# A change to a kernel

A Trainium2 kernel in raw Bass. Each change is traced through the code before it is run; then its result is given, and at the end why.

## The inputs

From the reference program:

~~~python
D_MODEL = 1024
BATCH = 1
SEQ = 512
DEPTH = 1
DEC_BATCH = 8
DEC_SEQ = 1
PAST_LEN = 4096
PAGE_SIZE = 128
PLE_DIM = 256
A_WIDTH = D_MODEL
A_GROUPS = 8
A_GROUP_DIM = A_WIDTH // A_GROUPS
A_CHUNK = 128
GLA_HEADS = 4
GLA_DK = D_MODEL // 2 // GLA_HEADS
GLA_DV = D_MODEL // GLA_HEADS
GLA_RANK = 16
GLA_TAU = 16.0
GLA_CHUNK = 16
PEER_HEADS = 8
PEER_NKEYS = 128
PEER_N = PEER_NKEYS * PEER_NKEYS
PEER_DKEY = 256
PEER_TOPK = 16
PEER_BLOCK = 128
DEEPNORM_ALPHA = (2.0 * DEPTH) ** 0.25
DEEPNORM_BETA = (8.0 * DEPTH) ** -0.25
LN_EPS = 1e-5
IN_SIZES = (A_WIDTH, A_WIDTH, GLA_HEADS * GLA_DK, GLA_HEADS * GLA_DK, GLA_HEADS * GLA_DV, GLA_HEADS * GLA_DV, GLA_RANK, D_MODEL, D_MODEL)
IN_COLS = sum(IN_SIZES)
kernel_name = 'hybrid_gmlp_gla_peer_decoder_step'
_drawn_inputs = setup_inputs
def setup_inputs(seed: int = 0) -> dict:
    key = jax.random.key(seed)
    ks = jax.random.split(key, 32)
    def nrm(k, shape, scale):
        return jax.random.normal(k, shape, jnp.float32) * scale
    return {
        'x_prompt': nrm(ks[0], (BATCH, SEQ, D_MODEL), 1.0),
        'x_sample': nrm(ks[1], (DEC_BATCH, DEC_SEQ, D_MODEL), 1.0),
        'state_gla': nrm(ks[2], (DEPTH, DEC_BATCH, GLA_HEADS, GLA_DK, GLA_DV), 0.5),
        'p_prompt': nrm(ks[3], (DEPTH, BATCH, SEQ, PLE_DIM), 1.0),
        'p_sample': nrm(ks[4], (DEPTH, DEC_BATCH, DEC_SEQ, PLE_DIM), 1.0),
        'w_in': nrm(ks[5], (DEPTH, D_MODEL, IN_COLS), D_MODEL ** -0.5),
        'w_s': nrm(ks[6], (DEPTH, A_GROUPS, A_CHUNK, A_CHUNK), A_CHUNK ** -0.5),
        'b_s': 1.0 + nrm(ks[7], (DEPTH, A_GROUPS, A_CHUNK), 0.1),
        'ln_v_g': 1.0 + nrm(ks[8], (DEPTH, A_WIDTH), 0.05),
        'ln_v_b': nrm(ks[9], (DEPTH, A_WIDTH), 0.02),
        'w_gk': nrm(ks[10], (DEPTH, GLA_RANK, GLA_HEADS * GLA_DK), GLA_RANK ** -0.5),
        'b_gk': nrm(ks[11], (DEPTH, GLA_HEADS * GLA_DK), 0.1),
        'gla_norm_g': 1.0 + nrm(ks[12], (DEPTH, GLA_DV), 0.05),
        'w_br_a': nrm(ks[13], (DEPTH, A_WIDTH, D_MODEL), A_WIDTH ** -0.5),
        'w_br_b': nrm(ks[14], (DEPTH, GLA_HEADS * GLA_DV, D_MODEL), (GLA_HEADS * GLA_DV) ** -0.5),
        'w_o': nrm(ks[15], (DEPTH, D_MODEL, D_MODEL), DEEPNORM_BETA * D_MODEL ** -0.5),
        'ln1_g': 1.0 + nrm(ks[16], (DEPTH, D_MODEL), 0.05),
        'ln1_b': nrm(ks[17], (DEPTH, D_MODEL), 0.02),
        'peer_wq': nrm(ks[18], (DEPTH, D_MODEL, PEER_HEADS * PEER_DKEY), D_MODEL ** -0.5),
        'peer_keys': nrm(ks[19], (DEPTH, PEER_HEADS, 2, PEER_NKEYS, PEER_DKEY // 2), (PEER_DKEY // 2) ** -0.5),
        'peer_u': nrm(ks[20], (DEPTH, PEER_N, D_MODEL), D_MODEL ** -0.5),
        'peer_v': nrm(ks[21], (DEPTH, PEER_N, D_MODEL), DEEPNORM_BETA),
        'ln2_g': 1.0 + nrm(ks[22], (DEPTH, D_MODEL), 0.05),
        'ln2_b': nrm(ks[23], (DEPTH, D_MODEL), 0.02),
        'w_pe': nrm(ks[24], (DEPTH, PLE_DIM, D_MODEL), PLE_DIM ** -0.5),
        'w_pg': nrm(ks[25], (DEPTH, D_MODEL, D_MODEL), D_MODEL ** -0.5),
    }
def setup_inputs(seed=0):
    import zlib
    import numpy as np
    out = dict(_drawn_inputs(seed))
    spreads = {}
    factors = {'ln_v_b': 2.857, 'ln2_b': 3.224}
    for name, (base, spread) in spreads.items():
        noise = np.random.default_rng([zlib.crc32(name.encode()), seed]).standard_normal(out[name].shape)
        drawn = base * np.exp(spread * noise) if base else spread * noise
        out[name] = __import__('jax').numpy.asarray(drawn.astype(out[name].dtype))
    for name, factor in factors.items():
        out[name] = (out[name] * factor).astype(out[name].dtype)
    return out
~~~

## The kernel

This version passes the check below. Parts that the changes do not touch are left out, as marked.

~~~python
import math
from contextlib import ExitStack
import concourse.bass as bass
from concourse import mybir
F32 = mybir.dt.float32
U32 = mybir.dt.uint32
ALU = mybir.AluOpType
ACT = mybir.ActivationFunctionType
AX = mybir.AxisListType
D = 1024
T, S = 512, 8
N = T + S
NT = T // 128
HALF = N // 2
KC = D // 128
G = 8
H, DK, DV, RANK = 4, 128, 256, 16
PH, NK, TOPK = 8, 128, 16
SLOTS = PH * TOPK
# ... lines 20 to 23 left out
BLOCKS = ["q0", "k0", "v0", "v1", "va0", "va1", "ua0", "ua1", "r0", "r1",
          "ga0", "ga1", "gb0", "gb1", "bra0", "bra1", "brb0", "brb1"]
RING = 3
ROUTE_PARTS = 7
LEAD = 2
# ... lines 29 to 34 stand in the diff
    return slice(128 * j, 128 * j + rows(j))
def jobs():
    out = [(None, "low", 0)]
    for i, b in enumerate(BLOCKS):
# ... lines 39 to 45 left out
JOBS = jobs()
# ... lines 47 to 50 left out
def decoder_step(nc, x_all, x_t, state, p_t, w_blk, w_gkl, w_gk, b_gk, ws_t, ws0, b_s, lnv_g, lnv_b, gn_g,
                 w_o, ln1_g, ln1_b, w_q, keys_t, u_tab, v_tab, ln2_g, ln2_b, w_pe, w_pg,
                 y_all, st_p, st_s, cv_p, cv_s):
    with ExitStack() as ctx:
        def sem(name):
            return ctx.enter_context(nc.semaphore(name))
        def tensor(name, shape, dt=F32):
            return ctx.enter_context(nc.sbuf_tensor(name, shape, dt))
        WORDS = 52288
        arena = tensor("arena", [128, WORDS])
        def at(off, *shape):
            n = math.prod(shape)
            assert off + n <= WORDS, (off, n)
            v = arena[:, off:off + n]
            if len(shape) == 2:
                v = v.rearrange("p (a b) -> p a b", a=shape[0])
            if len(shape) == 3:
                v = v.rearrange("p (a b c) -> p a b c", a=shape[0], b=shape[1])
            return v
        BW, TW = KC * 512, KC * N
        O_ACT = RING * BW
        O_V = O_ACT + 4 * TW
        O_TMP = O_V + 2 * (NT + 1) * D
# ... lines 74 to 90 left out
        oN = at(place[0] - 2 * H * 128, H, DV)
# ... lines 92 to 94 left out
        bsrow = thin[0:1, 0:G * 128]
        kpad = take(S, 128)
        dg = kpad[0:S, 0, 0:G * S].rearrange("p (a b) -> p a b", a=G)
        bs0 = kpad[0:1, 1, 0:G * S].rearrange("p (a b) -> p a b", a=G)
# ... lines 99 to 105 stand in the diff
        o = O_V + TW + (NT + 1) * D
        qN, qT, pT = at(o, 2, NK), at(o + 256, 2, 128), at(o + 512, 2, 128)
        assert o + 768 <= O_TMP
        ubuf = [at(O_TMP + D * i, D) for i in range(UB)]
# ... lines 110 to 116 stand in the diff
        cand = take(TOPK * TOPK)
        idxf, gatesS = take(SLOTS)[0:S], take(SLOTS)[0:S]
        diag = [take(128) for _ in range(DB)]
        ident = tensor("ident", [128, 128])
        idx = tensor("idx", [128, AHEAD, TOPK], U32)
        gates = tensor("gates", [128, AHEAD, TOPK])
# ... lines 123 to 131 left out
        bn, mv = tensor("bn", [128, 2, 6]), tensor("mv", [128, 2, 2])
        sd, rstd = tensor("sd", [128, 4]), tensor("rstd", [128, 4])
# ... lines 134 to 140 left out
        idxT = tensor("idxT", [SLOTS, S], U32)
        gateT, hS, aS = (tensor(n, [SLOTS, S]) for n in ("gateT", "hS", "aS"))
        wpad = tensor("wpad", [SLOTS, S, S])
        PJ = ctx.enter_context(nc.psum_tensor("PJ", [128, 2, 2, 512], F32))
        X = [ctx.enter_context(nc.psum_tensor(f"X{i}", [128, 1024], F32)) for i in range(2)]
        Y = PJ[:, 0, :, :]
        W = PJ[:, 1, :, :]
        RQ, RT = X[1][:, 0:512], X[1][:, 512:1024]
        xt_in, small_in, row_in, cvx, x_in = (sem(n) for n in ("xt_in", "small_in", "row_in", "cvx", "x_in"))
        blk_in = [sem(f"blk_in{i}") for i in range(RING)]
        const_ok, cst_v = sem("const_ok"), sem("cst_v")
        pj_done, pj_act, pj_dve = sem("pj_done"), sem("pj_act"), sem("pj_dve")
        act_chain, dve_chain, pool_chain = sem("act_chain"), sem("dve_chain"), sem("pool_chain")
        soft_part, log_ok, mid_ok, e_ok, qk_ok = (sem(n) for n in ("soft_part", "log_ok", "mid_ok", "e_ok", "qk_ok"))
        var_ok, sd_ok, vn_ok = sem("var_ok"), sem("sd_ok"), sem("vn_ok")
        z_done, ya_ok = sem("z_done"), sem("ya_ok")
        att_done, att_ok, knat_ok, o_done, kv_done, s_ok = (sem(n) for n in (
            "att_done", "att_ok", "knat_ok", "o_done", "kv_done", "s_ok"))
        ss_ok, orms_ok, on_ok, ot_done, yb_ok = (sem(n) for n in ("ss_ok", "orms_ok", "on_ok", "ot_done", "yb_ok"))
        s0_in = [sem("s0_in0"), sem("s0_in1")]
        kpad_ok, outer_done, s0_new, os_done = (sem(n) for n in ("kpad_ok", "outer_done", "s0_new", "os_done"))
        cv_out, stp_out = sem("cv_out"), sem("stp_out")
        s0_out = [sem("s0_out0"), sem("s0_out1")]
        wo_in, ln1_in, keys_in, wpg_in, wpe_in, ln2_in = (sem(n) for n in (
            "wo_in", "ln1_in", "keys_in", "wpg_in", "wpe_in", "ln2_in"))
        xr_in = [sem(f"xr_in{j}") for j in range(NT + 1)]
        wq_in = [sem(f"wq_in{i}") for i in range(4)]
        pt_in = sem("pt_in")
        w_done, x1_ok, tr_done, x1t_ok = (sem(n) for n in ("w_done", "x1_ok", "tr_done", "x1t_ok"))
        q_done, rq_read, qn_ok, qt_done, qt_ok, s_done, route_ok, exp_in, exp_ok = (sem(n) for n in (
            "q_done", "rq_read", "qn_ok", "qt_done", "qt_ok", "s_done", "route_ok", "exp_in", "exp_ok"))
        u_in = [sem(f"u_in{i}") for i in range(UB)]
        v_in = [sem(f"v_in{i}") for i in range(VB)]
        u_used, h_ok, w_ok, diag_ok, v_used, y_done = (sem(n) for n in (
            "u_used", "h_ok", "w_ok", "diag_ok", "v_used", "y_done"))
# ... lines 176 to 246 stand in the diff
            sp.dma_start(xT, x_t).then_inc(xt_in, 16)
            sp.dma_start(wgk, w_gk).then_inc(small_in, 16)
            sp.dma_start(bgk[:, :], b_gk).then_inc(small_in, 16)
            def load_block(i):
# ... lines 251 to 256 left out
            sp.dma_start(lnvg, lnv_g.partition_broadcast(128)).then_inc(row_in, 16)
            sp.dma_start(lnvb, lnv_b.partition_broadcast(128)).then_inc(row_in, 16)
            sp.dma_start(w00[:, :], ws0.partition_broadcast(S)).then_inc(row_in, 16)
# ... lines 260 to 288 left out
            sp.dma_start(ln1g, ln1_g.partition_broadcast(128)).then_inc(ln1_in, 16)
# ... lines 290 to 294 left out
            sp.wait_ge(pj_dve, len(JOBS) - BEFORE_BRANCH)
            sp.dma_start(ln1b, ln1_b.partition_broadcast(128)).then_inc(ln1_in, 16)
            for j in range(NT + 1):
# ... lines 298 to 314 stand in the diff
        @block.gpsimd
        def _(pool):
            pool.memset(ident[:, :], 0.0).then_inc(pool_chain, 1)
# ... lines 318 to 320 left out
            pool.memset(wpad[:, :, :], 0.0).then_inc(const_ok, 1)
            pool.iota(iotau[:, :], pattern=[[1, TOPK]], base=0, channel_multiplier=0).then_inc(pool_chain, 1)
            pool.wait_ge(pool_chain, 3)
            pool.tensor_copy(iota16[:, :], iotau[:, :]).then_inc(const_ok, 1)
            pool.affine_select(out=ident[:, :], in_=ident[:, :], compare_op=ALU.not_equal, fill=1.0, base=0,
# ... lines 326 to 364 stand in the diff
            def link(ins):
                chain[0] += 1
                ins.then_inc(act_chain, 1)
                act.wait_ge(act_chain, chain[0])
            def deviation(key, p, n, src):
                act.wait_ge(var_ok, SD[key] + 1)
                act.activation(sd[0:p, 0:n], src, ACT.Sqrt).then_inc(sd_ok, 1)
# ... lines 372 to 375 left out
            def evacuate(n):
                blk, kind, part = JOBS[n]
                act.wait_ge(pj_done, n + 1)
                half = PJ[:, n % 2, :, 0:HALF]
                if kind == "low":
                    act.activation(gkl.rearrange("p (a b) -> p a b", a=2), half[0:RANK], ACT.Copy).then_inc(pj_act, 1)
                elif kind == "decay":
                    act.activation(logT[:, part, :].rearrange("p (a b) -> p a b", a=2), half, ACT.Identity,
                                   bias=bgk[:, part:part + 1]).then_inc(pj_act, 1)
                elif kind == "columns":
# ... lines 386 to 388 left out
                    act.activation(t[:, c, :].rearrange("p (a b) -> p a b", a=2), half, func[name[:-1]],
                                   scale=DK ** -0.5 if name[:-1] == "q" else 1.0).then_inc(pj_act, 1)
                else:
# ... lines 392 to 395 left out
                    act.activation(t[0:p, part, c:c + 512], PJ[0:p, n % 2, 0, :], func[name[:-1]]).then_inc(pj_act, 1)
# ... lines 397 to 433 left out
            def gla_norm(j):
# ... lines 435 to 438 left out
                for h in range(H):
                    last = act.activation(oN[0:p, h, :], X[1][0:p, h * DV:(h + 1) * DV], ACT.Square,
                                          accum_out=ss[0:p, h:h + 1])
# ... lines 442 to 444 left out
                for h in range(H):
                    last = act.activation(oN[0:p, h, :], X[1][0:p, h * DV:(h + 1) * DV], ACT.Copy,
                                          scale=rstd[0:p, h:h + 1])
                last.then_inc(on_ok, 1)
            act.wait_ge(qk_ok, NT)
            for j in range(NT):
                act.wait_ge(att_done, j + 1)
                act.activation(knat, X[0][:, 512:1024].rearrange("p (a b) -> p a b", a=H), ACT.Copy).then_inc(knat_ok, 1)
# ... lines 453 to 455 left out
            act.activation(knat[0:S], X[0][0:S, 0:512].rearrange("p (a b) -> p a b", a=H), ACT.Copy).then_inc(knat_ok, 1)
# ... lines 457 to 460 left out
            def route(j, h, part):
# ... lines 462 to 464 left out
                elif part == 1:
                    act.wait_ge(qt_done, r + 1)
                    act.activation(qT[:, :, 0:p], RT[:, 0:256].rearrange("p (a b) -> p a b", a=2)[:, :, 0:p],
                                   ACT.Copy).then_inc(qt_ok, 1)
                elif part == 4:
                    act.wait_ge(exp_in, r + 1)
                    act.activation(ex[0:p, :], top[0:p, :], ACT.Exp, bias=soft[0:p, 0:1],
                                   accum_out=soft[0:p, 1:2]).then_inc(exp_ok, 1)
            def diagonals(n, ks):
                for k in ks:
                    m = n * TOPK + k
# ... lines 476 to 492 stand in the diff
                    route(*args)
                elif what == "sums":
                    diagonals(args[0], range(args[1], args[2]))
                elif what == "weights":
# ... lines 497 to 515 stand in the diff
            def link(ins):
                chain[0] += 1
                ins.then_inc(dve_chain, 1)
                v.wait_ge(dve_chain, chain[0])
            def row_stats(src, p):
                v.bn_stats(bn[0:p, 0, :], src[:, 0:512])
                link(v.bn_stats(bn[0:p, 1, :], src[:, 512:1024]))
                link(v.bn_aggr(mv[0:p, 0, :], bn[0:p].rearrange("p a b -> p (a b)")))
                v.tensor_scalar(mv[0:p, 0, 1:2], mv[0:p, 0, 1:2], EPS, None, ALU.add).then_inc(var_ok, 1)
            def inverse(key, p, n):
                v.wait_ge(sd_ok, SD[key] + 1)
                return v.reciprocal(rstd[0:p, 0:n], sd[0:p, 0:n])
            def layernorm(t, key, g, b, done):
                p = rows(key[1])
                row_stats(t, p)
                link(inverse(key, p, 1))
                link(v.tensor_scalar(t, t, mv[0:p, 0, 0:1], rstd[0:p, 0:1], ALU.subtract, ALU.mult))
                link(v.tensor_tensor(t, t, g[0:p], ALU.mult))
                v.tensor_tensor(t, t, b[0:p], ALU.add).then_inc(done, 1)
# ... lines 535 to 545 left out
            for j in range(NT):
                m = logT[:, :, 128 * j + 63:128 * j + 64].rearrange("p a b -> p (a b)")
                link(v.tensor_scalar(mid[:, j, 0, :], m, -1.0 / TAU, None, ALU.mult))
                v.tensor_scalar(mid[:, j, 1, :], m, 1.0 / TAU, None, ALU.mult).then_inc(mid_ok, 1)
            for j in range(NT):
                m = logT[:, :, 128 * j + 63:128 * j + 64].rearrange("p a b -> p (a b)")
                e = logT[:, :, 128 * j + 127:128 * j + 128].rearrange("p a b -> p (a b)")
                ins = v.tensor_tensor(fac[:, j, :], e, m, ALU.subtract)
# ... lines 554 to 588 left out
            def branch_b(j):
# ... lines 590 to 593 left out
                for q in range(2):
                    dst = rT[:, q::2, cols(j)]
# ... lines 596 to 601 left out
            for j in range(NT):
# ... lines 603 to 610 left out
                src = kv
# ... lines 612 to 645 left out
            for n in range(BEFORE_BRANCH, len(JOBS)):
                blk, _, part = JOBS[n]
# ... lines 648 to 658 left out
            def scaled_add(dst, src):
                p = dst.shape[0]
                chain[0] += 1
                v.scalar_tensor_tensor(out=dst.rearrange("p (a b) -> p a b", a=2),
                                       in0=dst.rearrange("p (a b) -> p a b", a=2), scalar=ALPHA, in1=src[0:p],
                                       op0=ALU.mult, op1=ALU.add).then_inc(dve_chain, 1)
                v.wait_ge(dve_chain, chain[0])
                v.sem_inc(y_read, 1)
# ... lines 667 to 672 left out
            def route(j, h, part):
                p, r = rows(j), ROUTE[j, h]
                if part == 0:
# ... lines 676 to 680 left out
                    v.tensor_scalar(mv[0:p, :, 1:2], mv[0:p, :, 1:2], EPS, None, ALU.add).then_inc(var_ok, 1)
# ... lines 682 to 687 left out
                elif part == 2:
                    v.wait_ge(s_done, r + 1)
                    v.tensor_copy(scores[0:p], RQ[0:p, 256:512].rearrange("p (a b) -> p a b", a=2)).then_inc(rq_read, 1)
# ... lines 691 to 695 left out
                elif part == 4:
# ... lines 697 to 701 left out
                    v.sem_inc(exp_in, 1)
# ... lines 703 to 712 left out
                else:
                    s = slice(h * TOPK, (h + 1) * TOPK)
                    v.wait_ge(exp_ok, r + 1)
                    link(v.reciprocal(soft[0:p, 2:3], soft[0:p, 1:2]))
                    m = (j * PH + h) % AHEAD
                    gate_out, idx_out = (gates[:, m, :], idx[:, m, :]) if j < NT else (gatesS[:, s], idxf[:, s])
                    v.tensor_scalar(gate_out[0:p], ex[0:p, :], soft[0:p, 2:3], None, ALU.mult)
                    link(v.scalar_tensor_tensor(out=idx_out[0:p], in0=e12[0:p, 0, :], scalar=float(NK),
                                                in1=e12[0:p, 1, :], op0=ALU.mult, op1=ALU.add))
# ... lines 722 to 792 stand in the diff
            pe.wait_ge(const_ok, 6)
            pe.wait_ge(small_in, 48)
            pe.wait_ge(xt_in, 16)
            def project(n):
                blk, kind, part = JOBS[n]
# ... lines 798 to 815 left out
                else:
                    src = {"bra": uaT, "brb": rT}.get(BLOCKS[blk][:-1] if blk is not None else "", xT)
# ... lines 818 to 877 left out
            for h in range(H):
# ... lines 879 to 887 left out
                for b in range(S):
                    last = mm(X[1][0:S, h * DV:(h + 1) * DV], qpad[:, b, :], S0[h % 2][:, b, :],
                              start=b == 0, stop=b == S - 1)
                last.then_inc(os_done, 1)
            pe.wait_ge(os_done, H)
            pe.sem_inc(o_done, 1)
            turn_output(NT)
# ... lines 895 to 930 stand in the diff
                last.then_inc(tr_done, 1)
            def queries(j, h):
                p, r = rows(j), ROUTE[j, h]
                pe.wait_ge(x1t_ok, TURN["x1", j] + 1)
# ... lines 935 to 941 stand in the diff
                last.then_inc(q_done, 1)
            def route(j, h, part):
                p, r = rows(j), ROUTE[j, h]
                if part == 1:
                    pe.wait_ge(qn_ok, 2 * r + 2)
                    for i in range(2):
                        last = nc.tensor.transpose(RT[:, i * 128:i * 128 + p], qN[0:p, i, :], ident[0:p, 0:p])
                    last.then_inc(qt_done, 1)
                elif part == 2:
                    pe.wait_ge(qt_ok, r + 1)
                    pe.wait_ge(keys_in, 16)
                    for i in range(2):
                        last = mm(RQ[0:p, 256 + i * 128:384 + i * 128], qT[:, i, 0:p], keysT[:, 2 * h + i, :],
                                  start=True, stop=True)
# ... lines 956 to 993 stand in the diff
                what, args = e[0], e[1:]
                if what in ("wo", "pg", "pe"):
                    wide(*e)
                elif what == "turn":
                    turn(*args)
                elif what == "q":
                    queries(*args)
                elif what == "route":
                    route(*args)
# ... lines 1003 to 1011 stand in the diff
    import numpy as np
    import concourse.bacc as bacc
    from concourse.bass_utils import run_bass_kernel_spmd
    a = {k: np.asarray(t) for k, t in inputs.items()}
# ... lines 1016 to 1022 left out
    for name in BLOCKS:
        kind, i = name[:-1], int(name[-1])
        if kind == "bra":
            src, c = a["w_br_a"][0], 512 * i
        elif kind == "brb":
            src, c = a["w_br_b"][0], 512 * i
        else:
            src, c = w_in, starts[kind] + 512 * i
# ... lines 1031 to 1059 left out
    for name, t in ins.items():
        arrays[f"in_{name}"] = np.ascontiguousarray(t)
        aps.append(nc.dram_tensor(f"in_{name}", t.shape, F32, kind="ExternalInput").ap())
    for name, shape in outs.items():
        aps.append(nc.dram_tensor(f"out_{name}", shape, F32, kind="ExternalOutput").ap())
# ... lines 1065 to 1071 left out
~~~

## The check

Each version is built for the chip and then run in the instruction-level simulator with its race detector on. The run must end, and the outputs must be finite and agree with the reference within bounds. A version can fail by a data race, a semaphore race, a deadlock, NaN or inf, wrong values, a read of memory that it has not written, or a refusal by the build. The simulator fills memory that was never written with NaN and refuses most reads of bytes that still belong to an earlier tile. The race detector takes semaphore waits and drains, with what follows from them, as order. Queue order serves between TensorE's matmuls and transposes, except in the row-tile case below; on another engine it does not order a compute instruction's write after an earlier compute instruction's read, whatever the distance. It also counts as data races, when nothing orders them, two engines on one PSUM bank and 32-partition quadrant, reads included; two matmuls from different row tiles of one tiling mode into one bank and quadrant; and two Pool instructions in which different Q7 cores both read or both write the same 16 partitions, the cores being counted from each operand's start partition. A wait on an engine's compute instruction covers its earlier compute instructions. Most reads of SBUF or PSUM bytes last written under another tensor's name are refused, padding included.

## Change 1, to the kernel above

~~~diff
--- before.py
+++ after.py
@@ -29,6 +29,9 @@
 AHEAD = 4
 UB, VB, DB = 4, 6, 6
 ITERS = NT * PH
+WO_AT = {1: 0, NT: 2, 2: 3, 3: 6}
+FIRST_SAMPLE = 5
+SAMPLE_DOTS_AT, SAMPLE_SUMS_AT = ITERS - 4, ITERS - 3
 def rows(j):
     return 128 if j < NT else S
 def cols(j):
@@ -99,7 +102,7 @@
         qpad = take(S, S)
         wgkl = take(KC, RANK)
         wq = [at(O_ACT + TW * i, KC, 512) for i in range(4)]
-        x1T = [at(2 * BW + D * i, KC, 128) for i in range(2)]
+        x1T, x2T = (at(2 * BW + D * i, KC, 128) for i in range(2))
         keysT = at(2 * BW + 2 * D, 2 * PH, NK)
         ln2g, ln2b, wpe = at(O_V, D), at(O_V + D, D), at(O_V + 2 * D, 2, D)
         x1 = at(O_V + TW, NT + 1, D)
@@ -110,7 +113,7 @@
         vbuf = [at(O_TMP + D * (UB + i), D) for i in range(VB)]
         place[0] = O_TMP + D * (UB + VB)
         sg = take(D)
-        ln1g, ln1b = sg, x1T[1].rearrange("p a b -> p (a b)")
+        ln1g, ln1b = sg, x2T.rearrange("p a b -> p (a b)")
         x1Ts = at(o + 768, KC, S)
         onehot = take(2, TOPK, TOPK)
         scores = onehot.rearrange("p a b c -> p (a b c)")[:, 0:2 * NK].rearrange("p (a b) -> p a b", a=2)
@@ -176,71 +179,105 @@
         y_read, x2_ok, x2t_ok, g_done, g_ok, pe_done, x3_ok = (sem(n) for n in (
             "y_read", "x2_ok", "x2t_ok", "g_done", "g_ok", "pe_done", "x3_ok"))
         it_done, it_ok = sem("it_done"), sem("it_ok")
-        xb_done, hs_ok, wpad_ok = sem("xb_done"), sem("hs_ok"), sem("wpad_ok")
+        xb_done, hs_ok, gs_ok, wpad_ok, ys_done = (sem(n) for n in ("xb_done", "hs_ok", "gs_ok", "wpad_ok", "ys_done"))
         y_out = sem("y_out")
         block = ctx.enter_context(nc.Block())
         def head_at(n):
             return n // PH, n % PH
         def step(n):
-            out = []
-            at_k = {"dots": 0, "sums": 0}
-            def slots(what, count):
-                if n + (what == "dots") in range(ITERS):
-                    out.append((what, n + (what == "dots"), at_k[what], at_k[what] + count))
-                at_k[what] += count
             j, h = head_at(max(n, 0))
             ahead = head_at(n + LEAD) if n + LEAD < ITERS else None
             following = head_at(n + LEAD + 1) if n + LEAD + 1 < ITERS else None
-            samples = (NT, (n - 5) // 3) if n >= 5 and (n - 5) % 3 == 0 and (n - 5) // 3 < PH else None
+            samples = (NT, (n - FIRST_SAMPLE) // 3) if n in range(FIRST_SAMPLE, FIRST_SAMPLE + 3 * PH, 3) else None
+            out = []
+            at_k = {"dots": 0, "sums": 0}
+            def upto(what, k):
+                m = n + (what == "dots")
+                if at_k[what] < k:
+                    if m in range(ITERS):
+                        out.append((what, m, at_k[what], k))
+                    at_k[what] = k
+            parts = []
+            if ahead:
+                parts += [("route", *ahead, part) for part in range(ROUTE_PARTS)]
+            if samples:
+                parts.insert(4, ("q", *samples))
+                parts += [("route", *samples, part) for part in range(ROUTE_PARTS)]
+            if following:
+                parts.insert(12 if samples else 5, ("q", *following))
+            wide = [("wo", j1) for j1, n1 in WO_AT.items() if n1 == n]
+            if h == 2 and j:
+                wide = [("pg", j - 1)]
+            if n == ITERS - 2:
+                wide = [("pg", NT)]
+            x1_parts = [("x1", j1, part) for j1, n1 in WO_AT.items() if n1 == n - 1 for part in range(4)]
+            for w in wide:
+                for part in range(4):
+                    parts.insert(min(len(parts), 2 + 3 * part), (*w, part))
+            parts = x1_parts + parts
+            if h == 3 and j or n == ITERS - 1:
+                parts.append(("pe", j - 1 if h == 3 else NT, 3))
+            turn = [("x2", j - 1)] if h == 1 and j else []
+            turn += [("x1", NT)] if n == FIRST_SAMPLE - 1 else []
+            turn += [("x1", j + 1)] if h == 5 and j + 1 < NT else []
+            turn += [("x2", NT)] if n == ITERS - 2 else []
+            for t in turn:
+                parts.insert(4 if t[0] == "x1" else 1, ("turn", *t)) if parts else parts.append(("turn", *t))
+            if n == ITERS - 2:
+                parts = [("turn", "x2", NT)] + [p for p in parts if p[0] != "turn"]
+            if n == SAMPLE_DOTS_AT - 1:
+                out.append(("samples",))
+            if n == SAMPLE_DOTS_AT:
+                out += [("sample dot", b) for b in range(S)]
             if h == 0 and j:
-                out.append(("x2", j - 1))
-            for part, (dots, sums) in enumerate(((2, 2), (3, 1), (1, 1), (1, 1), (1, 1), (1, 1), (0, 0))):
-                if ahead:
-                    out.append(("route", *ahead, part))
-                slots("sums", sums)
-                slots("dots", dots)
-                if part == 2 and samples:
-                    out.append(("q", *samples))
-            if 0 <= n < NT:
-                out.extend([("wo", n + 1), ("x1", n + 1)])
-            if h == 1 and j:
-                out.append(("turn", "x2", j - 1))
-            if h == 2 and j:
-                out.append(("pg", j - 1))
-            if h == 3 and j:
-                out.append(("pe", j - 1))
-            for part, (dots, sums) in enumerate(((1, 1), (1, 1), (1, 1), (1, 1), (1, 1), (0, 0), (0, 0))):
-                if samples:
-                    out.append(("route", *samples, part))
-                slots("sums", sums)
-                slots("dots", dots)
-                if part == 2:
-                    if n == NT:
-                        out.append(("turn", "x1", NT))
-                    if h == 5 and j + 1 < NT:
-                        out.append(("turn", "x1", j + 1))
-                if part == 3 and following:
-                    out.append(("q", *following))
-            slots("sums", TOPK - at_k["sums"])
-            slots("dots", TOPK - at_k["dots"])
+                upto("dots", 3)
+                for part in range(4):
+                    out.append(("x2", j - 1, part))
+                    upto("dots", 4 + part)
+                    upto("sums", part)
+            if n == SAMPLE_SUMS_AT:
+                out.append(("sample sums",))
+                upto("dots", 3)
+                for part in range(4):
+                    out.append(("x2", NT, part))
+                    upto("dots", 4 + part)
+                    upto("sums", 1 + part)
+            d0, s0 = at_k["dots"], at_k["sums"]
+            for i, part in enumerate(parts):
+                out.append(part)
+                f = (i + 1) / (len(parts) + 1)
+                upto("sums", s0 + int((TOPK - s0) * f))
+                upto("dots", min(TOPK, d0 + int((TOPK - d0) * f) + 1))
+            upto("sums", TOPK - 1)
+            upto("dots", TOPK)
+            upto("sums", TOPK)
             if n + 1 < ITERS:
                 out.append(("weights", n + 1))
             return out
-        PLAN = [("wo", 0), ("x1", 0), ("turn", "x1", 0), ("q", 0, 0)]
+        def whole(what, j):
+            return [(what, j, part) for part in range(4)]
+        PLAN = whole("wo", 0) + whole("x1", 0) + [("turn", "x1", 0), ("q", 0, 0)]
         PLAN += [("route", 0, 0, part) for part in range(ROUTE_PARTS)] + [("q", 0, 1)]
         for n in range(-1, ITERS):
             PLAN += step(n)
-        PLAN += [("samples",), ("x2", NT - 1), ("turn", "x2", NT - 1), ("pg", NT - 1), ("pe", NT - 1), ("sample sums",),
-                 ("x2", NT), ("turn", "x2", NT), ("pg", NT), ("pe", NT)]
+        PLAN += whole("x2", NT - 1) + [("turn", "x2", NT - 1)] + whole("pg", NT - 1) + [("pe", NT - 1, 3)]
         def numbers(keys):
             return {k: n for n, k in enumerate(keys)}
-        WIDE = numbers(e for e in PLAN if e[0] in ("wo", "pg", "pe"))
+        WIDE = numbers(e[:2] for e in PLAN if e[0] in ("wo", "pg", "pe") and e[2] == 3)
         TURN = numbers(e[1:] for e in PLAN if e[0] == "turn")
         ROUTE = numbers(e[1:3] for e in PLAN if e[0] == "q")
+        X1 = numbers(e[1] for e in PLAN if e[0] == "x1" and e[2] == 0)
+        X2 = numbers(e[1] for e in PLAN if e[0] == "x2" and e[2] == 0)
         SD = numbers([("va", j) for j in range(NT + 1)] + [("o", j) for j in range(NT + 1)]
-                     + [e if e[0] != "route" else e[:3] for e in PLAN
-                        if e[0] in ("x1", "x2") or (e[0] == "route" and e[3] == 0)])
-        READ = numbers(e for e in PLAN if e[0] in ("x1", "x2"))
+                     + [e[:2] if e[0] != "route" else e[:3] for e in PLAN
+                        if (e[0] in ("x1", "x2") and e[2] == 0) or (e[0] == "route" and e[3] == 0)])
+        READ = numbers(e[:2] for e in PLAN if e[0] in ("x1", "x2") and e[2] == 0)
+        LAST_X1 = list(X1)[-1]
+        def u_number(n, k):
+            return n * TOPK + k + (S if n > SAMPLE_DOTS_AT else 0)
+        def v_number(n, k):
+            return n * TOPK + k + (S if n >= SAMPLE_SUMS_AT else 0)
+        U_SAMPLE, V_SAMPLE = (SAMPLE_DOTS_AT + 1) * TOPK, SAMPLE_SUMS_AT * TOPK
         @block.sync
         def _(sp):
             sp.dma_start(wgkl, w_gkl).then_inc(small_in, 16)
@@ -298,17 +335,18 @@
                 sp.dma_start(x1[0:rows(j), j, :], x_all[cols(j), :]).then_inc(xr_in[j], 16)
             sp.dma_start(keysT, keys_t).then_inc(keys_in, 16)
             sp.dma_start(wq[3], w_q[3]).then_inc(wq_in[3], 16)
-            sp.wait_ge(w_done, WIDE["wo", NT] + 1)
+            sp.wait_ge(w_done, WIDE["wo", LAST_X1] + 1)
+            sp.dma_start(ln2g, ln2_g.partition_broadcast(128)).then_inc(ln2_in, 16)
+            sp.dma_start(ln2b, ln2_b.partition_broadcast(128)).then_inc(ln2_in, 16)
             for i in range(2):
                 sp.dma_start(ring[i], w_pg[i]).then_inc(wpg_in, 16)
             sp.dma_start(wpe, w_pe).then_inc(wpe_in, 16)
-            sp.dma_start(ln2g, ln2_g.partition_broadcast(128)).then_inc(ln2_in, 16)
-            sp.dma_start(ln2b, ln2_b.partition_broadcast(128)).then_inc(ln2_in, 16)
-            for j in range(NT + 1):
-                if j:
-                    sp.wait_ge(w_done, WIDE["pe", j - 1] + 1)
+            order = list(X2)
+            for i, j in enumerate(order):
+                if i:
+                    sp.wait_ge(w_done, WIDE["pe", order[i - 1]] + 1)
                 sp.dma_start(pT[:, :, 0:rows(j)], p_t[:, :, cols(j)]).then_inc(pt_in, 16)
-                sp.wait_ge(x3_ok, j + 1)
+                sp.wait_ge(x3_ok, i + 1)
                 sp.dma_start(y_all[cols(j), :], x1[0:rows(j), j, :]).then_inc(y_out, 16)
             sp.wait_ge(cv_out, 32)
             sp.wait_ge(y_out, 16 * (NT + 1))
@@ -326,39 +364,33 @@
                                pattern=[[-1, 128]], channel_multiplier=1).then_inc(const_ok, 1)
             pool.affine_select(out=mask, in_=mask, compare_op=ALU.is_ge, fill=0.0, base=0,
                                pattern=[[1, 128]], channel_multiplier=-1).then_inc(const_ok, 1)
-            def gather_u(n, k):
-                m = n * TOPK + k
+            def gather_u(m, rows_of):
                 if m >= UB:
                     pool.wait_ge(u_used, m - UB + 1)
-                pool.indirect_dma_start(ubuf[m % UB], None, u_tab, bass.IndirectOffsetOnAxis(
-                    idx[:, n % AHEAD, k:k + 1], 0)).then_inc(u_in[m % UB], 16)
-            def gather_v(n, k):
-                m = n * TOPK + k
+                pool.indirect_dma_start(ubuf[m % UB], None, u_tab, bass.IndirectOffsetOnAxis(rows_of, 0)).then_inc(
+                    u_in[m % UB], 16)
+            def gather_v(m, rows_of):
                 if m >= VB:
                     pool.wait_ge(v_used, m - VB + 1)
-                pool.indirect_dma_start(vbuf[m % VB], None, v_tab, bass.IndirectOffsetOnAxis(
-                    idx[:, n % AHEAD, k:k + 1], 0)).then_inc(v_in[m % VB], 16)
+                pool.indirect_dma_start(vbuf[m % VB], None, v_tab, bass.IndirectOffsetOnAxis(rows_of, 0)).then_inc(
+                    v_in[m % VB], 16)
             pool.wait_ge(route_ok, 1)
             for k in range(TOPK):
-                gather_u(0, k)
+                gather_u(u_number(0, k), idx[:, 0, k:k + 1])
             for n in range(ITERS):
                 if n + 1 < ITERS:
                     pool.wait_ge(route_ok, ROUTE[(n + 1) // PH, (n + 1) % PH] + 1)
+                if n == SAMPLE_DOTS_AT:
+                    pool.wait_ge(it_ok, 2)
+                    for b in range(S):
+                        gather_u(U_SAMPLE + b, idxT[:, b:b + 1])
+                if n == SAMPLE_SUMS_AT:
+                    for b in range(S):
+                        gather_v(V_SAMPLE + b, idxT[:, b:b + 1])
                 for k in range(TOPK):
                     if n + 1 < ITERS:
-                        gather_u(n + 1, k)
-                    gather_v(n, k)
-            pool.wait_ge(it_ok, 2)
-            for b in range(S):
-                m = ITERS * TOPK + b
-                pool.wait_ge(u_used, m - UB + 1)
-                pool.indirect_dma_start(ubuf[m % UB], None, u_tab, bass.IndirectOffsetOnAxis(
-                    idxT[:, b:b + 1], 0)).then_inc(u_in[m % UB], 16)
-            for b in range(S):
-                m = ITERS * TOPK + b
-                pool.wait_ge(v_used, m - VB + 1)
-                pool.indirect_dma_start(vbuf[m % VB], None, v_tab, bass.IndirectOffsetOnAxis(
-                    idxT[:, b:b + 1], 0)).then_inc(v_in[m % VB], 16)
+                        gather_u(u_number(n + 1, k), idx[:, (n + 1) % AHEAD, k:k + 1])
+                    gather_v(v_number(n, k), idx[:, n % AHEAD, k:k + 1])
         @block.scalar
         def _(act):
             chain = [0]
@@ -476,17 +508,18 @@
                     if k == 0:
                         act.wait_ge(w_ok, n + 1)
                     if m >= DB:
-                        act.wait_ge(v_used, m - DB + 1)
+                        act.wait_ge(v_used, v_number(*divmod(m - DB, TOPK)) + 1)
                     act.activation(diag[m % DB], ident[:, :], ACT.Copy, scale=wgt[:, n % 3, k:k + 1]).then_inc(diag_ok, 1)
             for e in PLAN:
                 what, args = e[0], e[1:]
                 if what in ("x1", "x2"):
-                    deviation(e, rows(args[0]), 1, mv[0:rows(args[0]), 0, 1:2])
+                    if args[1] == 0:
+                        deviation(e[:2], rows(args[0]), 1, mv[0:rows(args[0]), 0, 1:2])
                 elif what == "turn":
                     name, j = args
                     p = rows(j)
                     act.wait_ge(tr_done, TURN[args] + 1)
-                    dst = x1Ts if args == ("x1", NT) else x1T[j % 2][:, :, 0:p]
+                    dst = x1Ts if args == ("x1", NT) else (x1T if name == "x1" else x2T)[:, :, 0:p]
                     act.activation(dst, X[0][:, :].rearrange("p (a b) -> p a b", a=KC)[:, :, 0:p], ACT.Copy).then_inc(
                         x1t_ok, 1)
                 elif what == "route":
@@ -497,19 +530,19 @@
                     n = args[0]
                     act.wait_ge(h_ok, n + 1)
                     act.activation(hact[:, n % 2, :], hraw[:, n % 2, :], ACT.Gelu_apprx_tanh).then_inc(g_ok, 1)
-                elif what == "pg":
+                elif what == "pg" and args[1] == 3:
                     j = args[0]
                     p = rows(j)
-                    act.wait_ge(w_done, WIDE[e] + 1)
-                    if j:
-                        act.wait_ge(x3_ok, j)
+                    act.wait_ge(w_done, WIDE[e[:2]] + 1)
+                    if X2[j]:
+                        act.wait_ge(x3_ok, X2[j])
                     act.activation(sg[0:p, :].rearrange("p (a b) -> p a b", a=2), W[0:p], ACT.Sigmoid).then_inc(g_done, 1)
                 elif what == "samples":
                     act.wait_ge(it_done, 2)
-                    act.activation(gateT[:, :], RT[:, 0:8], ACT.Copy).then_inc(it_ok, 1)
-                elif what == "sample sums":
+                    act.activation(gateT[:, :], X[0][:, 512:512 + S], ACT.Copy).then_inc(it_ok, 1)
+                elif what == "sample dot" and args[0] == S - 1:
                     act.wait_ge(hs_ok, 1)
-                    act.activation(aS[:, :], hS[:, :], ACT.Gelu_apprx_tanh).then_inc(g_ok, 1)
+                    act.activation(aS[:, :], hS[:, :], ACT.Gelu_apprx_tanh).then_inc(gs_ok, 1)
         @block.vector
         def _(v):
             chain = [0]
@@ -722,71 +755,88 @@
                     v.sem_inc(route_ok, 1)
             def dots(n, ks):
                 for k in ks:
-                    m = n * TOPK + k
+                    m = u_number(n, k)
                     v.wait_ge(u_in[m % UB], 16 * (m // UB + 1))
                     t = ubuf[m % UB]
                     last = v.tensor_tensor_reduce(out=t, in0=t, in1=x1[:, n // PH, :], scale=1.0, scalar=0.0,
                                                   op0=ALU.mult, op1=ALU.add, accum_out=hraw[:, n % 2, k:k + 1])
                     last.then_inc(u_used, 1)
                 if TOPK - 1 in ks:
-                    v.wait_ge(u_used, (n + 1) * TOPK)
+                    v.wait_ge(u_used, u_number(n, TOPK - 1) + 1)
                     v.sem_inc(h_ok, 1)
             def weights(n):
+                if n >= 3:
+                    v.wait_ge(diag_ok, (n - 2) * TOPK)
                 v.wait_ge(g_ok, n + 1)
                 v.tensor_tensor(wgt[:, n % 3, :], hact[:, n % 2, :], gates[:, n % AHEAD, :], ALU.mult).then_inc(
                     w_ok, 1)
-            def sample_dots():
-                for b in range(S):
-                    m = ITERS * TOPK + b
-                    v.wait_ge(u_in[m % UB], 16 * (m // UB + 1))
-                    v.wait_ge(xb_done, b + 1)
-                    t = ubuf[m % UB].rearrange("p (a b) -> p a b", a=2)
-                    v.tensor_tensor_reduce(out=t, in0=t, in1=X[0][:, :].rearrange("p (a b) -> p a b", a=2), scale=1.0,
-                                           scalar=0.0, op0=ALU.mult, op1=ALU.add,
-                                           accum_out=hS[:, b:b + 1]).then_inc(u_used, 1)
-                v.wait_ge(u_used, ITERS * TOPK + S)
-                v.sem_inc(hs_ok, 1)
-                v.wait_ge(g_ok, ITERS + 1)
+            def sample_dot(b):
+                m = U_SAMPLE + b
+                v.wait_ge(u_in[m % UB], 16 * (m // UB + 1))
+                v.wait_ge(xb_done, b + 1)
+                t = ubuf[m % UB].rearrange("p (a b) -> p a b", a=2)
+                v.tensor_tensor_reduce(out=t, in0=t, in1=X[0][:, :].rearrange("p (a b) -> p a b", a=2), scale=1.0,
+                                       scalar=0.0, op0=ALU.mult, op1=ALU.add,
+                                       accum_out=hS[:, b:b + 1]).then_inc(u_used, 1)
+                if b == S - 1:
+                    v.wait_ge(u_used, U_SAMPLE + S)
+                    v.sem_inc(hs_ok, 1)
+            def sample_weights():
+                v.wait_ge(gs_ok, 1)
                 v.wait_ge(it_ok, 2)
                 v.tensor_tensor(wpad[:, :, :].rearrange("p a b -> p (a b)")[:, 0:S * S:S + 1], aS[:, :], gateT[:, :],
                                 ALU.mult).then_inc(wpad_ok, 1)
-            for e in PLAN:
-                what, args = e[0], e[1:]
-                if what in ("x1", "x2"):
-                    j = args[0]
-                    t = x1[0:rows(j), j, :]
+            def residual_norm(what, j, part):
+                p = rows(j)
+                t = x1[0:p, j, :]
+                g, b, done = (ln1g, ln1b, x1_ok) if what == "x1" else (ln2g, ln2b, x2_ok)
+                if part == 0:
                     if what == "x1":
                         v.wait_ge(ln1_in, 32)
                         v.wait_ge(xr_in[j], 16)
                         v.wait_ge(w_done, WIDE["wo", j] + 1)
                         scaled_add(t, W)
-                        layernorm(t, e, ln1g, ln1b, x1_ok)
                     else:
                         v.wait_ge(ln2_in, 32)
-                        v.wait_ge(y_done, j + 1)
-                        scaled_add(t, Y)
-                        layernorm(t, e, ln2g, ln2b, x2_ok)
+                        if j < NT:
+                            v.wait_ge(y_done, j + 1)
+                            scaled_add(t, Y)
+                        else:
+                            v.wait_ge(ys_done, 1)
+                            scaled_add(t, W)
+                    row_stats(t, p)
+                elif part == 1:
+                    link(inverse((what, j), p, 1))
+                    link(v.tensor_scalar(t, t, mv[0:p, 0, 0:1], rstd[0:p, 0:1], ALU.subtract, ALU.mult))
+                elif part == 2:
+                    link(v.tensor_tensor(t, t, g[0:p], ALU.mult))
+                else:
+                    v.tensor_tensor(t, t, b[0:p], ALU.add).then_inc(done, 1)
+            for e in PLAN:
+                what, args = e[0], e[1:]
+                if what in ("x1", "x2"):
+                    residual_norm(*e)
                 elif what == "route":
                     route(*args)
                 elif what == "dots":
                     dots(args[0], range(args[1], args[2]))
                 elif what == "weights":
-                    if args[0] >= 3:
-                        v.wait_ge(diag_ok, (args[0] - 2) * TOPK)
                     weights(args[0])
                 elif what == "pe":
                     j = args[0]
                     p = rows(j)
-                    v.wait_ge(g_done, j + 1)
-                    v.wait_ge(w_done, WIDE[e] + 1)
+                    v.wait_ge(g_done, X2[j] + 1)
+                    v.wait_ge(w_done, WIDE[e[:2]] + 1)
                     s2 = sg[0:p, :].rearrange("p (a b) -> p a b", a=2)
                     link(v.tensor_tensor(s2, s2, W[0:p], ALU.mult))
                     v.tensor_tensor(x1[0:p, j, :], x1[0:p, j, :], sg[0:p, :], ALU.add).then_inc(x3_ok, 1)
                 elif what == "samples":
                     v.wait_ge(it_done, 2)
-                    v.tensor_copy(idxT[:, :], RQ[:, 0:8]).then_inc(it_ok, 1)
+                    v.tensor_copy(idxT[:, :], X[0][:, 0:S]).then_inc(it_ok, 1)
+                elif what == "sample dot":
+                    sample_dot(*args)
                 elif what == "sample sums":
-                    sample_dots()
+                    sample_weights()
         @block.tensor
         def _(pe):
             mm = nc.tensor.matmul
@@ -895,36 +945,46 @@
             pe.wait_ge(yb_ok, NT + 1)
             for n in range(BEFORE_GATES, len(JOBS)):
                 project(n)
-            def wide(what, j):
+            def wide(what, j, part):
                 p = rows(j)
                 if what == "wo":
-                    if j:
-                        pe.wait_ge(y_read, READ["x1", j - 1] + 1)
+                    if part == 0 and X1[j]:
+                        pe.wait_ge(y_read, READ["x1", list(X1)[X1[j] - 1]] + 1)
                     lhs = [gaT[:, c, cols(j)] for c in range(KC)]
                     rhs = [[ring[s][:, c, :] for c in range(KC)] for s in range(2)]
                 elif what == "pg":
-                    pe.wait_ge(y_read, READ["x1", NT] + 1)
-                    if j:
-                        pe.wait_ge(x3_ok, j)
-                    pe.wait_ge(x1t_ok, TURN["x2", j] + 1)
-                    pe.wait_ge(wpg_in, 32)
-                    lhs = [x1T[j % 2][:, c, 0:p] for c in range(KC)]
+                    if part == 0:
+                        pe.wait_ge(y_read, READ["x1", LAST_X1] + 1)
+                        if j == NT:
+                            pe.wait_ge(y_read, READ["x2", NT] + 1)
+                        if X2[j]:
+                            pe.wait_ge(x3_ok, X2[j])
+                        pe.wait_ge(x1t_ok, TURN["x2", j] + 1)
+                        pe.wait_ge(wpg_in, 32)
+                    lhs = [x2T[:, c, 0:p] for c in range(KC)]
                     rhs = [[ring[s][:, c, :] for c in range(KC)] for s in range(2)]
                 else:
-                    pe.wait_ge(g_done, j + 1)
+                    pe.wait_ge(g_done, X2[j] + 1)
                     pe.wait_ge(wpe_in, 16)
-                    pe.wait_ge(pt_in, 16 * (j + 1))
+                    pe.wait_ge(pt_in, 16 * (X2[j] + 1))
                     lhs = [pT[:, c, 0:p] for c in range(2)]
                     rhs = [[wpe[:, c, 512 * s:512 * s + 512] for c in range(2)] for s in range(2)]
-                for c in range(len(lhs)):
+                chunks = range(2) if what == "pe" else range(2 * part, 2 * part + 2)
+                for c in chunks:
                     for s in range(2):
                         last = mm(W[0:p, s, :], lhs[c], rhs[s][c], start=c == 0, stop=c == len(lhs) - 1)
-                last.then_inc(w_done, 1)
+                if part == 3:
+                    last.then_inc(w_done, 1)
             def turn(what, j):
                 p = rows(j)
-                pe.wait_ge(x1_ok if what == "x1" else x2_ok, j + 1)
+                if what == "x1":
+                    pe.wait_ge(x1_ok, X1[j] + 1)
+                else:
+                    pe.wait_ge(x2_ok, X2[j] + 1)
                 if TURN[what, j]:
                     pe.wait_ge(x1t_ok, TURN[what, j])
+                if (what, j) == ("x2", NT):
+                    pe.wait_ge(u_used, U_SAMPLE + S)
                 for c in range(KC):
                     last = nc.tensor.transpose(X[0][:, c * 128:c * 128 + p], x1[0:p, j, c * 128:(c + 1) * 128],
                                                ident[0:p, 0:p])
@@ -935,7 +995,7 @@
                 if r:
                     pe.wait_ge(rq_read, r)
                 pe.wait_ge(wq_in[h // 2], 16)
-                src = x1T[j % 2] if j < NT else x1Ts
+                src = x1T if j < NT else x1Ts
                 for c in range(KC):
                     last = mm(RQ[0:p, 0:256], src[:, c, 0:p], wq[h // 2][:, c, (h % 2) * 256:(h % 2 + 1) * 256],
                               start=c == 0, stop=c == KC - 1)
@@ -956,38 +1016,39 @@
                     last.then_inc(s_done, 1)
             def sums(n, ks):
                 for k in ks:
-                    m = n * TOPK + k
-                    first, final = m % SLOTS == 0, m % SLOTS == SLOTS - 1
+                    m, d = v_number(n, k), n * TOPK + k
+                    first, final = d % SLOTS == 0, d % SLOTS == SLOTS - 1
                     if first and n:
                         pe.wait_ge(y_read, READ["x2", n // PH - 1] + 1)
                     pe.wait_ge(v_in[m % VB], 16 * (m // VB + 1))
-                    pe.wait_ge(diag_ok, m + 1)
+                    pe.wait_ge(diag_ok, d + 1)
                     for s in range(2):
-                        last = mm(Y[:, s, :], diag[m % DB], vbuf[m % VB][:, 512 * s:512 * s + 512], start=first, stop=final)
+                        last = mm(Y[:, s, :], diag[d % DB], vbuf[m % VB][:, 512 * s:512 * s + 512], start=first, stop=final)
                     last.then_inc(v_used, 1)
                     if final:
                         pe.wait_ge(v_used, m + 1)
                         pe.sem_inc(y_done, 1)
+            def sample_row(b):
+                if b == 0:
+                    pe.wait_ge(it_ok, 2)
+                else:
+                    pe.wait_ge(u_used, U_SAMPLE + b)
+                for s in range(2):
+                    last = mm(X[0][:, 512 * s:512 * s + 512], ident[0:S, b:b + 1].broadcast_to([S, 128]),
+                              x1[0:S, NT, 512 * s:512 * s + 512], start=True, stop=True)
+                last.then_inc(xb_done, 1)
             def sample_sums():
-                pe.wait_ge(x1t_ok, TURN["x2", NT - 1] + 1)
+                pe.wait_ge(wpad_ok, 1)
+                pe.wait_ge(x3_ok, NT - 1)
                 for b in range(S):
-                    if b:
-                        pe.wait_ge(u_used, ITERS * TOPK + b)
-                    for s in range(2):
-                        last = mm(X[0][:, 512 * s:512 * s + 512], ident[0:S, b:b + 1].broadcast_to([S, 128]),
-                                  x1[0:S, NT, 512 * s:512 * s + 512], start=True, stop=True)
-                    last.then_inc(xb_done, 1)
-                pe.wait_ge(wpad_ok, 1)
-                pe.wait_ge(y_read, READ["x2", NT - 1] + 1)
-                for b in range(S):
-                    m = ITERS * TOPK + b
+                    m = V_SAMPLE + b
                     pe.wait_ge(v_in[m % VB], 16 * (m // VB + 1))
                     for s in range(2):
-                        last = mm(Y[0:S, s, :], wpad[:, b, :], vbuf[m % VB][:, 512 * s:512 * s + 512],
+                        last = mm(W[0:S, s, :], wpad[:, b, :], vbuf[m % VB][:, 512 * s:512 * s + 512],
                                   start=b == 0, stop=b == S - 1)
                     last.then_inc(v_used, 1)
-                pe.wait_ge(v_used, ITERS * TOPK + S)
-                pe.sem_inc(y_done, 1)
+                pe.wait_ge(v_used, V_SAMPLE + S)
+                pe.sem_inc(ys_done, 1)
             pe.wait_ge(pj_dve, len(JOBS) - BEFORE_BRANCH)
             pe.wait_ge(wo_in, 32)
             for e in PLAN:
@@ -1003,9 +1064,12 @@
                 elif what == "sums":
                     sums(args[0], range(args[1], args[2]))
                 elif what == "samples":
-                    pe.wait_ge(route_ok, len(ROUTE))
-                    nc.tensor.transpose(RQ[:, 0:8], idxf, ident[0:S, 0:S]).then_inc(it_done, 1)
-                    nc.tensor.transpose(RT[:, 0:8], gatesS, ident[0:S, 0:S]).then_inc(it_done, 1)
+                    pe.wait_ge(route_ok, ROUTE[NT, PH - 1] + 1)
+                    pe.wait_ge(x1t_ok, TURN["x2", NT - 2] + 1)
+                    nc.tensor.transpose(X[0][:, 0:S], idxf, ident[0:S, 0:S]).then_inc(it_done, 1)
+                    nc.tensor.transpose(X[0][:, 512:512 + S], gatesS, ident[0:S, 0:S]).then_inc(it_done, 1)
+                elif what == "sample dot":
+                    sample_row(*args)
                 elif what == "sample sums":
                     sample_sums()
 def kernel(**inputs):
~~~

### Trace

1. Hunks in order.
- Constants: `WO_AT`, `FIRST_SAMPLE` 5, `SAMPLE_DOTS_AT` 28, `SAMPLE_SUMS_AT` 29.
- `x1T, x2T`: two parity buffers become one per purpose, at the same addresses. `ln1b` lies on `x2T`.
- Semaphores `gs_ok` and `ys_done` are added.
- `step`: x1, x2, wo and pg are cut into four parts, with dots and sums spread between them. New numberings are `X1`, `X2`, `u_number`, `v_number`.
- SP: ln2 loads move ahead of w_pg. y stores follow `X2` order.
- Pool: sample gathers move into iterations 28 and 29.
- ACT: sample transposes are read from X[0]; gelu of the samples raises `gs_ok`.
- DVE: `sample_dot`, `sample_weights`, `residual_norm` by parts.
- PE: `wide` by parts; turn and sums renumbered; sample rows go to X[0], sample sums to W, sample transposes to X[0].

2. Event orders by hand. wo and x1 run 0, 1, 4, 2, 3 (wo at steps 0, 2, 3, 6; x1 at 1, 3, 4, 7). x2 runs 0 (step 8), 1 (16), 2 (24), 4 (29), 3 (end). `WIDE` is wo0, wo1, wo4, wo2, wo3, pg0, pe0, pg1, pe1, pg2, pe2, pg4, pe4, pg3, pe3. `TURN` is x1 0, x1 4 (step 4), x1 1 (5), x2 0 (9), x1 2 (13), x2 1 (17), x1 3 (21), x2 2 (25), x2 4 (30), x2 3. `READ` is x1 in its order as 0..4, then x2 0, 1, 2, 4, 3 as 5..9. Each semaphore is raised in that order by one engine, so the indexed waits count correctly. Tuple lengths hold: `e[2]` is read only after the name test.

3. Is `x1T`, now single, overwritten while queries still need it? Query (0,7) is issued at step 4. At step 5 the turn is inserted at index 4, ahead of q (4,0) and of q (1,0). ACT writes after `act.wait_ge(tr_done, TURN[args] + 1)`, and those transposes follow query (0,7) on PE. Steps 13 and 21 repeat this: (1,7) goes at 12, (2,0) after the turn at 13. Sample queries read `x1Ts`, written at step 4. The overwrite is ordered.

4. Does `x2T` destroy `ln1b` early? The last x1 (3) is at step 7. The first `x2T` write is turn x2 0 at step 9, behind `x2_ok`, which DVE raises after x1 3. `sg`, which is `ln1g`, is first written by pg0's sigmoid at step 10, behind that same turn. No overlap in time.

5. Can the parts of a norm lose `mv`, `sd` or `rstd` to a route? `parts = x1_parts + parts` puts the four x1 parts first, before any route part. Step 4's turn at index 4 lands after them. x2 parts are emitted before the list, with only dots and sums between; those touch `hraw`, `ubuf` and PE. Each route finishes its seven parts inside its step. In `residual_norm`, part 0 ends at `var_ok`, part 1 waits `sd_ok` through `inverse`, and parts 1 and 2 are linked. ACT's deviation runs only for part 0, and `SD` lists the same order. The scratch stays whole.

6. RQ order: at a sample step the list is a0 a1 a2 a3 qs a4 a5 a6 s0 s1 s2 s3 q s4 s5 s6. Thus each query follows the previous route's part 2, which raises `rq_read`; `pe.wait_ge(rq_read, r)` is satisfiable. At a plain step q sits after a4, which also works. `route_ok` counts in that order and Pool's waits use `ROUTE`.

7. Slots of u. `u_number(28,15)` is 463; samples are 464..471; `u_number(29,0)` is 29·16+8 = 472. DVE runs dots(28) in step 27, samples at the head of step 28, then dots(29). Pool gathers in that same order. `16 * (m // UB + 1)` therefore matches. `u_used` totals 520. For v: sums(28) ends at 463, samples 464..471, `v_number(29,0)` 472, ending at 519. `diagonals` at m=464 waits `v_number(28,10)+1` = 459, and at m=470 waits 473, correct for `diag[m % 6]`.

8. Deadlock around the samples? Pool at n=28 waits `it_ok` 2, given at the start of step 27, which needs route (4,7), finished in step 26. Sample gather 464 waits `u_used` 461, met by dots(28). PE row b waits `u_used` 464+b and DVE dot b waits `xb_done` b+1; they alternate. At n=29, v gather 469 waits `v_used` 464, all of sums(28). Gather 471 waits 466, the first two sample sums. Those wait `wpad_ok`, and DVE's "sample sums" comes before dots(30), which need gathers queued behind. `gs_ok` comes from ACT in step 28. `x3_ok` 3 comes from pe2 in step 27. DVE's x2 4 then waits `ys_done` after three dots, whose u(30,0..2) need v(29,0..1), with `v_used` at least 468, met by then. It moves.

9. Does the dots lead starve? u(n+1,k) is queued behind v(n,k-1), needing sums(n,k-7). Widest lead is about five (d0=7, s0=3), and below the seven that would block. The end pair, sums 15 and dots 16, is safe.

10. `idx` reuse: step n writes slot (n+2)%4, last read by v(n-2). DVE has by then waited `u_in` of u(n,15), issued after Pool's `v_used` wait for v(n-1,14), which covers v(n-2). Closed by that chain.

11. X[0] banks. Sample transposes wait `x1t_ok` of turn x2 2. DVE reads columns 0:8 and ACT reads 512:520, two banks of 2 KiB, so no collision; the Trainium skill's PSUM page makes a bank 512 fp32. `sample_row` waits `it_ok` 2, both readers. Turn x2 4 waits `u_used` 472, the last DVE read.

12. W banks. Sample sums wait `x3_ok` 3, so DVE's pe2 read is over and ACT's sigmoid before it. `start=b == 0` restarts both banks. pg4 waits `y_read` 9, after DVE's `scaled_add` from W; pg3 waits `x3_ok` 4. wo4 waits READ x1 1, wo2 waits x1 4, wo3 waits x1 2. Parts of one `wide` accumulate with nothing else writing W between them: step 3 holds x1 4's read first, then wo2. Chunks 0-1, 2-3, 4-5, 6-7 give start at 0 and stop at 7; pe uses both chunks at once.

13. x1 rows of the samples: x2 4 writes after `ys_done`, and PE raises it after the sample rows, which read x1 earlier in its queue. The turn reads after `x2_ok` 4. For j below 4, dots of block j end behind `v.wait_ge(u_used, ...)` before x2 j. The y store waits `x3_ok` i+1 in `X2` order, and `pT` reloads wait `w_done` of the preceding pe.

14. ln2 loads into O_V after `w_done` 5, past every wo; w_pg into the ring likewise. The place of `gaT` is left out, but the wait stands after its last printed reader.

15. `weights` still waits `diag_ok`, now inside the function; g_ok counts main iterations only. Steps 30 and 31: parts are turn, then pg4 ×4, then pe4 alone. Order holds.

16. Nothing open remains. The riskiest new access is sample sums into W between pe2 and pg4; it is closed by `pe.wait_ge(x3_ok, NT - 1)` and `pe.wait_ge(y_read, READ["x2", NT] + 1)`. Forecast: the version should pass, with residual doubt from left-out lines.

Verdict before the run: it passes the check (chance of passing: 86 in 100).

### Result

The version passed the check.

## Why change 1 passed

A near version deadlocked:

~~~text
DeadlockException: Deadlock detected!
simulate(): machine quiescent with 39 timeline(s) still parked — deadlock:
  core 0 I-12581: parked on SemWait { wait: SyncWait { sync_type: semaphore, id: 192, ant_name: Some("y_read"), wait_mode: sem_ge_imm, wait_value: Some(3), wait_reg: None }, receive_overhead_ns: 29 }
  core 0 I-141: parked on SemWait { wait: SyncWait { sync_type: semaphore, id: 163, ant_name: Some("w_done"), wait_mode: sem_ge_imm, wait_value: Some(5), wait_reg: None }, receive_overhead_ns: 0 }
[cut]
~~~

From that version to this one:

~~~diff
--- before.py
+++ after.py
@@ -211,10 +211,9 @@
             if n == ITERS - 2:
                 wide = [("pg", NT)]
+            x1_parts = [("x1", j1, part) for j1, n1 in WO_AT.items() if n1 == n - 1 for part in range(4)]
             for w in wide:
                 for part in range(4):
                     parts.insert(min(len(parts), 2 + 3 * part), (*w, part))
-            for j1, n1 in WO_AT.items():
-                if n1 == n - 1:
-                    parts += [("x1", j1, part) for part in range(4)]
+            parts = x1_parts + parts
             if h == 3 and j or n == ITERS - 1:
                 parts.append(("pe", j - 1 if h == 3 else NT, 3))
~~~

The place that could most easily break is step 3, where `wo` 2 and `x1` 4 meet in one list. The `wo` 2 matmuls overwrite W, so part 0 waits `pe.wait_ge(y_read, READ["x1", list(X1)[X1[j] - 1]] + 1)`. The x1 order is 0, 1, 4, 2, 3, so the value is 3, given only when `x1` 4 has read W on DVE. `parts = x1_parts + parts` puts all four `x1` 4 parts ahead.

The near version appended them at the end. Its step 3 on PE is route (0,5) parts 0 and 1, then `wo` 2 part 0, which parks on `y_read` 3 with the count at 2. Route part 2, whose matmuls raise `s_done`, stands behind it. DVE waits `v.wait_ge(s_done, r + 1)` in that route part and never reaches `x1` 4, so `y_read` stays at 2.

The message names `y_read` with wait value 3. Its `w_done` wait of 5 matches SP's `WIDE["wo", LAST_X1] + 1`, a consequence. The engine of each id is not printed, but of the printed waits on `y_read` only the one of `wo` 2 has the value 3. The deciding rule comes from the code: both engines follow one `PLAN`, so a wait's increment must come from an entry reachable without the waiting one.

On a chip. No chip run of this version is shown, and a pass in the simulator leaves that open.

The trace in hindsight. The forecast was right. Step 12 decided it with "step 3 holds x1 4's read first, then wo2", but only as W protection. Step 5 quoted the line that matters and credited it with scratch order; the cycle it prevents was never traced, and step 16 named sample sums as the riskiest place instead.

Step 8 is false in "PE row b waits `u_used` 464+b": row 0 waits `it_ok` 2, as step 11 states; the others wait 465 to 471. Step 9 is one short in "below the seven that would block": by its own rule the dot with index k needs the sum with index k-7, so dots may run seven ahead of sums and a lead of eight blocks. The widest lead of five stays clear either way. The other counts recheck.

Step 14 rested partly on left-out lines for `gaT`. The pass settles that doubt for the simulator only.

To carry over. When one plan drives several engines and a change reorders or splits its entries, check for each cross-engine wait that the engine giving the increment can reach it without anything that the parked engine does behind its wait.
